# Two transformer layers with latent and grouped-query attention and routed experts

A Trainium2 kernel in raw Bass, and a series of changes to it. Each change is traced through the code, then its result is given.

Layer 0 uses latent attention and layer 1 grouped-query attention, and each is followed by a mixture of experts over 25 row tiles, some of them run in a loop with a runtime count. SP streams weights through a four-slot SBUF ring, whose order, slots and semaphore counts are fixed in `order` and `place`. The tensor engine multiplies and transposes into PSUM, the scalar engine does copies, exponentials, squares and the modulation rows, and the vector engine does norms, softmax scaling, routing and the residuals. Pool scatters rows to a DRAM table and gathers the experts' results back into the buffers `e_g`. Most working buffers are views of fixed arena offsets that are reused between phases, and only explicit semaphore counts order the engines.

## The inputs

The reference program's inputs, by name, type and shape:

~~~text
x_prompt: float32 [1, 128, 1024]
x_sample: float32 [1, 512, 1024]
cache_mla: float32 [1, 1, 128, 288]
cache_gqa: float32 [1, 1, 128, 2, 4, 64]
c: float32 [1, 1024]
c_ctx: float32 [1024]
ada_w: float32 [2, 1024, 6144]
ada_b: float32 [2, 6144]
norm_mix: float32 [2, 1024]
norm_ffn: float32 [2, 1024]
mla_w_dq: float32 [1, 1024, 384]
mla_q_norm: float32 [1, 384]
mla_w_uq: float32 [1, 384, 1536]
mla_w_dkv: float32 [1, 1024, 288]
mla_kv_norm: float32 [1, 256]
mla_w_uk: float32 [1, 256, 16, 64]
mla_w_uv: float32 [1, 256, 16, 64]
mla_w_o: float32 [1, 1024, 1024]
gqa_w_qkv: float32 [1, 1024, 1536]
gqa_q_norm: float32 [1, 64]
gqa_k_norm: float32 [1, 64]
gqa_w_o: float32 [1, 1024, 1024]
moe_w_group: float32 [2, 1024, 4]
moe_b_group: float32 [2, 4]
moe_w_expert: float32 [2, 1024, 16]
moe_b_expert: float32 [2, 16]
moe_w_gate: float32 [2, 16, 1024, 256]
moe_w_up: float32 [2, 16, 1024, 256]
moe_w_down: float32 [2, 16, 256, 1024]
final_norm: float32 [1024]
~~~

## The kernel

This version passes the check below. Parts that the changes do not touch are left out, as marked.

~~~python
from contextlib import ExitStack
import numpy as np
import concourse.bass as bass
from concourse import mybir
F32 = mybir.dt.float32
I32 = mybir.dt.int32
ALU = mybir.AluOpType
ACT = mybir.ActivationFunctionType
AX = mybir.AxisListType
ds = bass.ds
P = 128
D = 1024
KD = D // P
NTILE = 5
LAT = NTILE - 1
NKEYT = 6
KEYS = NKEYT * P
LKEYS = 5 * P
EPS = 1e-6
HEADS = 16
NOPE, ROPE, VD = 64, 32, 64
QD = NOPE + ROPE
QL, KVL = 384, 256
KV = KVL + ROPE
KVH, HD = 4, 64
NG, EPG = 4, 4
NE = NG * EPG
NR = NG + NE
FF = 256
TOK = NTILE * P
PAIRS = 2 * TOK
SLOT_TILES = (PAIRS - NE) // P + NE
GRID_W = 64
BANK = 512
SLOT = 4096
NSLOT = 4
ADA_ITEMS = 12
PARTS = ((0, 2), (2, 5), (5, 6))
PART_ENDS = (4, 10, 12)
NQ, NK = HEADS * HD, KVH * HD
SCALE = (QD ** -0.5, HD ** -0.5)
ROUNDS = (SLOT_TILES - 2) // 2
LOOPED = 2 * ROUNDS
MASKED = -3.0e38
C_ID, C_ONE, C_TRI, C_CM = 0, P, 2 * P, 3 * P
C_SM = C_CM + LAT * ROPE
C_CG = C_SM + LAT * ROPE
C_SG = C_CG + LAT * HD
C_R4 = C_SG + LAT * HD
C_TI = C_R4 + NG
C_RND = C_TI + SLOT_TILES
C_OV = C_RND + ROUNDS
C_END = C_OV + NTILE
MODV = 2 * KD
STATS = {"mix0": (0, 0), "ffn0": (1, 1), "mix1": (2, 3), "ffn1": (3, 4), "end": (4, 6)}
VB_COND, VB_QN, VB_END = 0, 16, 19
def bmid(ap, n):
    return ap.unsqueeze(1).broadcast_to([ap.shape[0], n, ap.shape[1]])
def blast(ap, n):
    return ap.unsqueeze(2).broadcast_to([ap.shape[0], ap.shape[1], n])
def split(ap, a):
    return ap.rearrange("p (a b) -> p a b", a=a)
A_HEADS = HEADS * KEYS + NKEYT * D + 3 * TOK
ARENA = A_HEADS + 5632 + QL
R_SH = 0
R_EX = R_SH + NTILE * (NG + 1)
R_W = R_EX + NTILE * (NG + 1)
R_FREE = R_W + 2 * NTILE
R_M = R_FREE + NTILE * (NG + NE + NG + NE + 2 * EPG + 4 + NG + 2 * EPG + 2 * NE)
MATRICES = (("dq", "dkv", "uk", "uv", "uq0", "uq1", "wo0", "wo1"), ("qkv0", "qkv1", "qkv2", "gwo0", "gwo1"))
def program(nc, ctx, A, O):
    def sb(name, cols, dt=F32):
        return ctx.enter_context(nc.sbuf_tensor(name, [P, cols], dt))
    def split_rows(ap):
        return ap.rearrange("p (a b) -> p a b", b=P)
    sems = {}
    def S(name, layer=None):
        key = name if layer is None else f"{name}_{layer}"
        if key not in sems:
            sems[key] = ctx.enter_context(nc.semaphore(key))
        return sems[key]
    const = sb("const", C_END)
    X = sb("X", NTILE * D)
# ... lines 84 to 91 left out
    rbias, rw = sb("rbias", 2 * NR), sb("rw", KD * NR)
    ring = sb("ring", NSLOT * SLOT)
    ssq, rstd, st = sb("ssq", NTILE), sb("rstd", NTILE), sb("st", 2 * NTILE)
    hst, hsum, hinv = sb("hst", HEADS), sb("hsum", HEADS), sb("hinv", HEADS)
# ... lines 96 to 99 left out
    ps = ctx.enter_context(nc.psum_tensor("ps", [P, 8 * BANK], F32))
    slots = nc.dram_tensor("slot_rows", (SLOT_TILES * P, D), F32).ap()
    modraw = [nc.dram_tensor(f"mod_raw{l}", (6, 2, D), F32).ap() for l in range(2)]
    modrow = [nc.dram_tensor(f"mod_rows{l}", (6, 2, D), F32).ap() for l in range(2)]
    ident, ones, tri = const[:, C_ID:C_ID + P], const[:, C_ONE:C_ONE + P], const[:, C_TRI:C_TRI + P]
    def bank(b, n=BANK, at=0):
        return ps[:, b * BANK + at:b * BANK + at + n]
    def ar(at, n):
        return arena[:, at:at + n]
    def xt(t):
        return X[:, ds(t * D, D)]
    m_kT, m_V, m_qlT = ar(0, HEADS * KEYS), ar(HEADS * KEYS, NKEYT * D), ar(A_HEADS - 3 * TOK, 3 * TOK)
    qT, Pb, PT = ar(A_HEADS, HEADS * P), ar(A_HEADS + 2048, 2 * LKEYS), ar(A_HEADS + 3328, 2 * LKEYS)
    oT, qls = ar(A_HEADS + 4608, D), ar(A_HEADS + 5632, QL)
    q_tok, q_cos, q_sin = ar(A_HEADS + 2048, HEADS * QD), ar(A_HEADS + 3584, 512), ar(A_HEADS + 4096, 512)
    m_ckvT, m_krT = ar(A_HEADS, 2 * KEYS), ar(A_HEADS + 2 * KEYS, KEYS)
    m_ql, m_key = ar(4 * D, 2 * QL), ar(5 * D, NKEYT * KV)
    m_junk, m_rope = ar(7 * D, D), ar(8 * D, 2 * ROPE)
    g_kT, g_V, g_qT = ar(0, KVH * KEYS), ar(3072, NKEYT * NK), ar(4608, 8 * TOK)
    g_qk, g_cache = ar(13824, 2 * (NQ + NK)), ar(18944, NK)
    g_a, g_b, g_junk = ar(16384, NQ + NK), ar(17664, NQ + NK), ar(19200, D)
    e_row, e_h, e_hT = ar(0, 4 * D), ar(4 * D, NTILE * D), ar(9 * D, 2 * D)
    e_junk, e_r = ar(11 * D, D), ar(12 * D, 1600)
    e_xs, e_xsT = ar(14000, 2 * D), ar(16048, 2 * D)
    e_sil, e_hid, e_hidT, e_y = ar(18096, 2 * FF), ar(18608, 2 * FF), ar(19120, 2 * FF), ar(19632, 2 * D)
    e_g = ar(21696, 4 * D)
    w_pair = e_r[:, R_W:R_W + 2 * NTILE]
    ffn_junk = ar(18432, D)
    mod_raw = (ar(9 * D, 2 * BANK), ar(19632, 2 * BANK))
    xn = [lambda t, o=o: ar(o + (t % 2) * D, D) for o in (0, 9728)]
    hT = [lambda t, o=o: ar(o + (2 + t % 2) * D, D) for o in (0, 9728)]
    def pbuf(h, n):
        return Pb[:, (h % 2) * LKEYS:(h % 2) * LKEYS + n]
    def ptbuf(h, n):
        return PT[:, (h % 2) * LKEYS:(h % 2) * LKEYS + n]
    def spair(h, n):
        return ps[:, (h % 2) * 2 * BANK:(h % 2) * 2 * BANK + n]
    def scores(h, keys):
        return split(spair(h, 2 * BANK), 2)[:, :, 0:keys // 2] if keys > P else split(spair(h, keys), 1)
    def oT_block(h):
        b = h // 2
        return ps[64 * (h % 2):64 * (h % 2) + 64, 6 * BANK + b * P:6 * BANK + (b + 1) * P]
    place, uses, order = {}, [0] * NSLOT, []
    def item(name):
        s = len(order) % NSLOT
        uses[s] += 1
        place[name] = (s, 32 * uses[s], len(order))
        order.append(name)
    def use_of(n):
        kind, l, t = order[n]
        if kind in ("gu", "dn"):
            return S("gu_done" if kind == "gu" else "y_done", l), t + 1
        if kind == "ada":
            return S("ada_made"), ADA_ITEMS * l + t + 1
        return S("ring_used"), sum(x[0] not in ("gu", "dn", "ada") for x in order[:n + 1])
    ada_first = ([(0, n) for n in range(PART_ENDS[1])], [(1, n) for n in range(PART_ENDS[0], PART_ENDS[1])])
    ada_ranks = [[(l, n) for n in range(PART_ENDS[1], PART_ENDS[2])] for l in range(2)]
    ada_routing = ([(1, n) for n in range(PART_ENDS[0])], [])
    for l in range(2):
        for a in ada_first[l]:
            item(("ada", *a))
        for n in MATRICES[l]:
            item((n, l, 0))
        for a in ada_ranks[l] + ada_routing[l]:
            item(("ada", *a))
        item(("gu", l, 0))
        for t in range(SLOT_TILES):
            if t + 1 < SLOT_TILES:
                item(("gu", l, t + 1))
            item(("dn", l, t))
    def slot_of(name, cols):
        s = place[name][0]
        return ring[:, s * SLOT:s * SLOT + cols]
    def wait_landed(pe, name, more=0, less=0):
        s, v, _ = place[name]
        pe.wait_ge(S(f"ring_landed{s}"), more + (v - less))
    def rounds_needed(eng, l):
        eng.wait_ge(S("routed", l), 1)
        return eng.value_load(rounds[0:1, 0:1], min_val=1, max_val=ROUNDS)
    def tiles_before(l, it):
        return it + NTILE * l
    rows_of = {"dq": A["mla_w_dq"][0], "dkv": A["mla_w_dkv"][0], "uk": A["mla_w_uk"], "uv": A["mla_w_uv"],
               "uq": A["mla_w_uq"][0], "wo": A["mla_w_o"][0], "qkv": A["gqa_w_qkv"][0], "gwo": A["gqa_w_o"][0]}
    cols_of = {"dq": (QL, 0), "dkv": (KV, 0), "uk": (D, 0), "uv": (D, 0), "uq0": (768, 0), "uq1": (768, 768)}
    for n in (*MATRICES[0], *MATRICES[1]):
        cols_of.setdefault(n, (BANK, BANK * int(n[-1]) if n[-1].isdigit() else 0))
    first_inputs = [(vecb[0:VB_END, :], A["vec_b"]), (const[:], A["const"])]
    inputs = [(X[:, 0:D], A["x_prompt"][0]), (split(X[:, D:], LAT), A["x_sample"][0].rearrange("(t p) n -> p t n", p=P)),
# ... lines 188 to 196 left out
    def _(sp):
        def free(n, R=None):
            if n < NSLOT:
                return
            kind, l, t = order[n - NSLOT]
            if kind not in ("gu", "dn"):
                sp.wait_ge(*use_of(n - NSLOT))
                return
            sp.wait_ge(S("gu_done" if kind == "gu" else "y_done", l), R * 2 + (t - LOOPED + 1))
            sp.nop().then_inc(S("slots_used"), 1)
            with sp.Fori(0, ROUNDS) as i:
                with sp.If(i >= R):
                    sp.nop().then_inc(S(f"ring_landed{n % NSLOT}"), 32)
        def load(name, src, cols, off, R=None):
            s, _, n = place[name]
            free(n, R)
            kk = src.shape[0] // P
            w = split(ring[:, s * SLOT:s * SLOT + kk * cols], kk)
            src = src.rearrange("(k p) n -> p k n", p=P)
            ha = (kk + 1) // 2
            sp.dma_start(w[:, 0:ha], src[:, 0:ha, off:off + cols]).then_inc(S(f"ring_landed{s}"), 16)
            sp.dma_start(w[:, ha:kk], src[:, ha:kk, off:off + cols]).then_inc(S(f"ring_landed{s}"), 16)
        def load_gu(l, t, e):
            s = place[("gu", l, t)][0]
            w = split(ring[:, s * SLOT:(s + 1) * SLOT], KD)
            for m, name in enumerate(("moe_w_gate", "moe_w_up")):
                src = A[name][l][ds(e, 1)].rearrange("e (k p) n -> p (e k) n", p=P)
                sp.dma_start(w[:, :, m * FF:(m + 1) * FF], src).then_inc(S(f"ring_landed{s}"), 16)
        def load_dn(l, t, e):
            s = place[("dn", l, t)][0]
            w = split(ring[:, s * SLOT:s * SLOT + 2 * D], 2)
            src = A["moe_w_down"][l][ds(e, 1)].rearrange("e (k p) n -> p (e k) n", p=P)
            for k in range(2):
                sp.dma_start(w[:, k:k + 1], src[:, k:k + 1]).then_inc(S(f"ring_landed{s}"), 16)
        def load_rows(l, t, u, used=None):
            if used is not None:
                sp.wait_ge(S("xs_used", l), used)
            sp.dma_start(e_xs[:, (u % 2) * D:(u % 2 + 1) * D], slots[ds(t * P, P), :]).then_inc(S(f"xs_landed{u % 2}", l), 16)
        def expert_of(t):
            return sp.value_load(expert[0:1, ds(t, 1)], min_val=0, max_val=NE - 1)
        def load_ada(items, R=None):
            for l, n in items:
                load(("ada", l, n), A["ada_w"][l], BANK, n * BANK, R)
        R = None
        for l in range(2):
            load_ada(ada_first[l], R)
            for n in MATRICES[l]:
                load((n, l, 0), rows_of[n.rstrip("012")], *cols_of[n])
            load_ada(ada_ranks[l] + ada_routing[l])
            R = rounds_needed(sp, l)
            sp.wait_ge(S("rows_scattered", l), 16 * 2 * NTILE)
            load_rows(l, 0, 0)
            load_rows(l, 1, 1)
            e = expert_of(0)
            sp.wait_ge(S("ada_made"), 2 * ADA_ITEMS if l else ADA_ITEMS + PART_ENDS[0])
            load_gu(l, 0, e)
            def turn(t, u, before=None):
                e, e_next = expert_of(t), expert_of(t + 1)
                if u:
                    sp.wait_ge(S("gu_done", l), t)
                load_gu(l, u + 1, e_next)
                if u + 2 < SLOT_TILES:
                    load_rows(l, t + 2, u, t + 1)
                if u >= 2:
                    sp.wait_ge(S("y_done", l), t - 1 if before is None else before)
                load_dn(l, u, e)
            for t in range(2):
                turn(t, t)
            with sp.Fori(1, ROUNDS) as i:
                with sp.If(i < R):
                    for u in range(2):
                        turn(i * 2 + u, u + 2)
            before = sp.value_load(rounds[0:1, 1:2], min_val=1, max_val=LOOPED - 1)
            for t in range(LOOPED, SLOT_TILES - 1):
                turn(R * 2 + (t - LOOPED), t, before if t == LOOPED else R * 2 + (t - LOOPED - 1))
            e = expert_of(R * 2 + (SLOT_TILES - 1 - LOOPED))
            sp.wait_ge(S("y_done", l), R * 2 + (SLOT_TILES - 2 - LOOPED))
            load_dn(l, SLOT_TILES - 1, e)
        for t in range(NTILE):
            sp.wait_ge(S("y_ready"), t + 1)
            dst = O[0][0] if t == 0 else O[1][0, (t - 1) * P:t * P, :]
            sp.dma_start(dst, e_h[:, t * D:(t + 1) * D]).then_inc(S("results_stored"), 16)
        sp.wait_ge(S("results_stored"), 16 * NTILE)
    @block.gpsimd
    def _(pool):
        pool.memset(zeros[:], 0.0).then_inc(S("zero_made"), 1)
        pool.wait_ge(S("zero_made"), 1)
        pool.wait_ge(S("ada_made"), PART_ENDS[1])
        for t in range(SLOT_TILES):
            pool.dma_start(split_rows(slots[t * P:(t + 1) * P, :]), bmid(zeros[:], KD)).then_inc(S("table_zeroed"), 16)
        pool.wait_ge(S("table_zeroed"), 16 * SLOT_TILES)
        pool.wait_ge(S("turned_out", 0), NKEYT)
        pool.wait_ge(S("state_stored", 0), 16)
        nc.gpsimd.tensor_copy(split(m_kT[64:96, :], HEADS), bmid(m_krT[64:96, :], HEADS)).then_inc(S("rope_keys"), 1)
        for l in range(2):
            pool.wait_ge(S("routed", l), 1)
            for t in range(NTILE):
                for c in range(2):
                    pool.indirect_dma_start(
                        slots, bass.IndirectOffsetOnAxis(ap=slot_i[:, 2 * t + c:2 * t + c + 1], axis=0),
                        e_h[:, t * D:(t + 1) * D], None).then_inc(S("rows_scattered", l), 16)
            pool.wait_ge(S("rows_scattered", l), 16 * 2 * NTILE)
            pool.wait_ge(S("last_stored"), 32 * (l + 1))
            for t in range(NTILE):
                if t >= 2:
                    pool.wait_ge(S("combined", l), t - 1)
                for c in range(2):
                    pool.indirect_dma_start(
                        e_g[:, (2 * (t % 2) + c) * D:(2 * (t % 2) + c + 1) * D], None, slots,
                        bass.IndirectOffsetOnAxis(ap=slot_i[:, 2 * t + c:2 * t + c + 1], axis=0))\
                        .then_inc(S(f"gathered{t % 2}", l), 16)
    @block.scalar
    def _(act):
        for dst, src in first_inputs:
            act.dma_start(dst, src).then_inc(S("first_inputs"), 16)
        for dst, src in inputs:
            act.dma_start(dst, src).then_inc(S("inputs"), 16)
        act.wait_ge(S("cols_ready"), 1)
        act.activation(cond[:], colb[:, VB_COND:VB_COND + 2 * KD], ACT.Silu).then_inc(S("cond_ready"), 1)
        def square(t, junk):
            act.activation(junk, xt(t), ACT.Square, accum_out=ssq[:, t:t + 1]).then_inc(S("squared"), 1)
            act.drain()
        def root(name, a, b, batch=0):
            n = STATS[name][1] + batch + 1
            act.wait_ge(S("mean"), n)
            act.activation(st[:, NTILE + a:NTILE + b], st[:, a:b], ACT.Sqrt).then_inc(S("root"), 1)
        def mod_out(items):
            for l, n in items:
                g = ADA_ITEMS * l + n
                act.wait_ge(S("ada_made"), g + 1)
                if g >= 2:
                    act.wait_ge(S(f"mod_raw_out{n % 2}"), 16 * (g // 2))
                raw = mod_raw[g >= PART_ENDS[1]][0:2, (n % 2) * BANK:(n % 2 + 1) * BANK]
                act.activation(raw, bank(4 + n % 2)[0:2, :], ACT.Copy).then_inc(S("ada_out"), 1)
                act.wait_ge(S("ada_out"), g + 1)
                half = slice((n % 2) * BANK, (n % 2 + 1) * BANK)
                act.dma_start(modraw[l][n // 2, :, half], raw).then_inc(S(f"mod_raw_out{n % 2}"), 16)
        def mod_part(l, part):
            a, b = PARTS[part]
            for half in range(2):
                act.wait_ge(S(f"mod_raw_out{half}"), 16 * (ADA_ITEMS // 2 * l + b))
            if part == 1:
                act.wait_ge(S("mod_cols"), l + 1)
            rows = MODV * (b - a)
            act.dma_start(modt[0:rows, :], modraw[l][a:b].rearrange("c v (k p) -> (c v k) p", p=P)).then_inc(S("mod_landed"), 16)
            at = (6 * l + a) * MODV
            act.dma_start(mod_vec[0:rows, :], A["vec_m"][at:at + rows]).then_inc(S("mod_landed"), 16)
            if part:
                act.wait_ge(S("mod_ready"), 3 * l + part + 1)
                act.dma_start(modrow[l][a:b].rearrange("c v (k p) -> (c v k) p", p=P), modt[0:rows, :]).then_inc(S("mod_stored"), 16)
                act.wait_ge(S("mod_stored"), 16 * (2 * l + part))
        def rows_in(dst, l, c, v, sem):
            act.dma_start(dst, modrow[l][c, v:v + 1, :].broadcast_to([P, D])).then_inc(sem, 16)
        def scale(l, t):
            if t == 0:
                act.wait_ge(S("weighted"), l + 1)
            act.wait_ge(S(f"gathered{t % 2}", l), 32 * (t // 2 + 1))
            a = e_g[:, 2 * (t % 2) * D:(2 * (t % 2) + 1) * D]
            act.activation(a, a, ACT.Copy, scale=w_pair[:, t:t + 1]).then_inc(S("scaled"), 1)
        def heads(l, it, keys, before_end=None):
            past = tiles_before(l, it)
            def out(half):
                act.wait_ge(S("pv_done"), past * HEADS + (half + 1) * 8)
                act.activation(oT[:, half * BANK:(half + 1) * BANK], bank(6 + half), ACT.Copy).then_inc(S("oT_ready"), 1)
            for h in range(HEADS + 2):
                if h >= 2:
                    j = h - 2
                    act.wait_ge(S("p_turned"), past * HEADS + j + 1)
                    if j >= 2:
                        act.wait_ge(S("pv_done"), past * HEADS + j - 1)
                    act.activation(ptbuf(j, keys), ps[:, 4 * BANK:4 * BANK + keys], ACT.Copy).then_inc(S("pt_ready"), 1)
                if h < HEADS:
                    act.wait_ge(S("max_ready"), past * HEADS + h + 1)
                    act.activation(split(pbuf(h, keys), 2 if keys > P else 1), scores(h, keys), ACT.Exp, bias=hst[:, h:h + 1],
                                   accum_out=hsum[:, h:h + 1]).then_inc(S("exp_ready"), 1)
                if h == 12:
                    out(0)
                if h == 13 and before_end:
                    before_end()
            out(1)
        def early_squares(l):
            act.wait_ge(S("mix_out"), tiles_before(l, LAT))
            for t in range(LAT):
                square(t, ffn_junk)
        def experts(l):
            for v in range(2):
                for n, c in ((0, 4), (1, 3)):
                    rows_in(e_row[:, (2 * v + n) * D:(2 * v + n + 1) * D], l, c, v, S("rows_e", l))
            act.dma_start(split(rw[:], KD)[:, :, 0:NG], A["moe_w_group"][l].rearrange("(k p) n -> p k n", p=P))\
                .then_inc(S("router_landed", l), 16)
            act.dma_start(split(rw[:], KD)[:, :, NG:NR], A["moe_w_expert"][l].rearrange("(k p) n -> p k n", p=P))\
                .then_inc(S("router_landed", l), 16)
            root(f"ffn{l}", 0, LAT)
            def hT_out(t):
                act.wait_ge(S("h_turned", l), t + 1)
                if t >= 2:
                    act.wait_ge(S("logits", l), t - 1)
                act.activation(e_hT[:, (t % 2) * D:(t % 2 + 1) * D], ps[:, 0:D], ACT.Copy).then_inc(S("hT_out", l), 1)
            hT_out(0)
            act.wait_ge(S("mix_out"), tiles_before(l, NTILE))
            square(LAT, ffn_junk)
            root(f"ffn{l}", LAT, NTILE, 1)
            for t in range(1, NTILE):
                hT_out(t)
            mod_out(ada_ranks[l])
            act.wait_ge(S("shifted", l), 1)
            act.activation(r_ex, r_sh, ACT.Exp).then_inc(S("r_exp", l), 1)
            mod_out(ada_routing[l])
            mod_part(l, 2)
            for v in range(2):
                rows_in(gate_rows[:, v * D:(v + 1) * D], l, 5, v, S("gates_m", l))
            if l == 0:
                mod_part(1, 0)
            def sil(t, u):
                act.wait_ge(S("gu_done", l), t + 1)
                act.activation(e_sil[:, (u % 2) * FF:(u % 2 + 1) * FF], bank(2 + u % 2, FF), ACT.Silu).then_inc(S("sil_ready", l), 1)
            def y_out(t, u, r, last=False):
                act.wait_ge(S("y_done", l), t + 1)
                act.wait_ge(S(f"y_stored{u % 2}", l), r * 16 + 16)
                y = e_y[:, (u % 2) * D:(u % 2 + 1) * D]
                act.activation(y, ps[:, 6 * BANK:8 * BANK], ACT.Copy).then_inc(S("y_out", l), 1)
                act.wait_ge(S("y_out", l), t + 2)
                stored = S("last_stored") if last else S(f"y_stored{u % 2}", l)
                act.dma_start(slots[ds(t * P, P), :], y).then_inc(stored, 16)
            act.drain().then_inc(S("y_out", l), 1)
            for b in range(2):
                act.drain().then_inc(S(f"y_stored{b}", l), 16)
            R = rounds_needed(act, l)
            sil(0, 0)
            with act.Fori(0, ROUNDS) as i:
                with act.If(i < R):
                    for u in range(2):
                        sil(i * 2 + (u + 1), u + 1)
                        y_out(i * 2 + u, u, i)
            for k in range(SLOT_TILES - LOOPED):
                if k + 1 < SLOT_TILES - LOOPED:
                    sil(R * 2 + (k + 1), k + 1)
                y_out(R * 2 + k, k, R + k // 2, k >= SLOT_TILES - LOOPED - 2)
        r_sh, r_ex = e_r[:, R_SH:R_SH + NTILE * (NG + 1)], e_r[:, R_EX:R_EX + NTILE * (NG + 1)]
        mod_out(ada_first[0][:2])
        act.wait_ge(S("inputs"), 16 * len(inputs))
        for t in range(NTILE):
            square(t, m_junk)
            if t == 2:
                mod_out(ada_first[0][2:3])
        root("mix0", 0, NTILE)
        def turned_m(t):
            j = t if t > 0 else 5 if t == 0 else 0
            act.wait_ge(S("turned", 0), t + 2)
            if t >= 0:
# ... lines 447 to 450 left out
            act.activation(m_krT[64:96, j * P:(j + 1) * P], ps[0:ROPE, 5 * BANK + 2 * P:5 * BANK + 3 * P], ACT.Copy)\
                .then_inc(S("turned_out", 0), 1)
        mod_out(ada_first[0][3:PART_ENDS[0]])
        mod_part(0, 0)
        mod_out(ada_first[0][PART_ENDS[0]:])
        mod_part(0, 1)
        for v in range(2):
            rows_in(gate_rows[:, v * D:(v + 1) * D], 0, 2, v, S("gates_a", 0))
        turned_m(-1)
        for t in range(NTILE):
# ... lines 461 to 465 left out
            if t == 0:
                act.wait_ge(S("proj_out", 0), 1)
                act.dma_start(O[2][0, 0], m_key[:, 5 * KV:6 * KV]).then_inc(S("state_stored", 0), 16)
            else:
                turned_m(t - 1)
        turned_m(NTILE - 1)
# ... lines 472 to 479 left out
        def ql(it):
            act.activation(split(qls, 3), split(m_qlT, 3)[:, :, ds(it * P, P)], ACT.Copy).then_inc(S("ql_ready"), 1)
        def q_stage(it):
            act.wait_ge(S("q_made"), it + 1)
            act.activation(split(q_tok, 4), split(ps[:, 0:4 * BANK], 4)[:, :, 0:4 * QD], ACT.Copy, scale=SCALE[0])\
                .then_inc(S("q_out"), 1)
            act.wait_ge(S("q_turned"), it + 1)
            act.activation(qT[0:QD, 0:D], ps[0:QD, 0:D], ACT.Copy).then_inc(S("q_ready", 0), 1)
        ql(0)
        q_stage(0)
        heads(0, 0, P, lambda: ql(1))
        q_stage(1)
        with act.Fori(0, LAT - 1) as i:
            heads(0, i + 1, LKEYS, lambda: ql(i + 2))
            q_stage(i + 2)
        heads(0, LAT, LKEYS, lambda: early_squares(0))
        experts(0)
        act.wait_ge(S("last_stored"), 32)
        scale(0, 0)
        scale(0, 1)
        mod_out(ada_first[1][:1])
        for t in range(NTILE):
            if t + 2 < NTILE:
                scale(0, t + 2)
            act.wait_ge(S("combined", 0), t + 1)
            square(t, ar(0, D))
            if t == 1:
                mod_out(ada_first[1][1:2])
        root("mix1", 0, NTILE)
        mod_out(ada_first[1][2:])
        act.dma_start(g_V[:, 0:NK], A["cache_gqa"][0, 0, :, 1].rearrange("t h d -> t (h d)")).then_inc(S("cache_landed"), 16)
        act.dma_start(g_cache, A["cache_gqa"][0, 0, :, 0].rearrange("t h d -> t (h d)")).then_inc(S("cache_landed"), 16)
        mod_part(1, 1)
        for v in range(2):
            rows_in(gate_rows[:, v * D:(v + 1) * D], 1, 2, v, S("gates_a", 1))
        def turned_g(t):
            j = t if t > 0 else 5 if t == 0 else 0
            act.wait_ge(S("turned", 1), t + 2)
            if t >= 0:
                act.activation(split(g_qT, 8)[:, :, t * P:(t + 1) * P], split(ps[:, 5 * BANK:7 * BANK], 8), ACT.Copy,
                               scale=SCALE[1])
            for half in range(2):
                last = act.activation(split(g_kT[half * HD:(half + 1) * HD, :], KVH)[:, :, j * P:(j + 1) * P],
                                      split(bank(7)[0:HD, :], KVH), ACT.Copy)
            last.then_inc(S("turned_out", 1), 1)
        turned_g(-1)
        for t in range(NTILE):
            act.wait_ge(S("projected", 1), t + 1)
            if t >= 2:
                act.wait_ge(S("turned", 1), t)
            act.activation(g_qk[:, (t % 2) * (NQ + NK):(t % 2 + 1) * (NQ + NK)], ps[:, 2 * BANK:2 * BANK + NQ + NK], ACT.Copy)
            j = t if t > 0 else 5
            act.activation(g_V[:, j * NK:(j + 1) * NK], bank(4, NK, NK), ACT.Copy).then_inc(S("proj_out", 1), 1)
            act.wait_ge(S("proj_mean", 1), t + 1)
            act.activation(pst[:, 40:60], pst[:, 20:40], ACT.Sqrt).then_inc(S("proj_root", 1), 1)
            if t == 0:
                act.wait_ge(S("qk_ready"), 1)
                act.dma_start(O[3][0, 0, :, 0].rearrange("t h d -> t (h d)"), g_qk[:, NQ:NQ + NK]).then_inc(S("state_stored", 1), 16)
                act.wait_ge(S("proj_out", 1), 1)
                act.dma_start(O[3][0, 0, :, 1].rearrange("t h d -> t (h d)"), g_V[:, 5 * NK:6 * NK]).then_inc(S("state_stored", 1), 16)
            else:
                turned_g(t - 1)
                if t == 1:
                    act.wait_ge(S("state_stored", 1), 32)
        turned_g(NTILE - 1)
        def q_stage_g(it):
            act.activation(split(qT[:, 0:D], 8), split(g_qT, 8)[:, :, ds(it * P, P)], ACT.Copy).then_inc(S("q_ready", 1), 1)
# ... lines 547 to 558 left out
        for t in range(NTILE):
            act.wait_ge(S("combined", 1), t + 1)
            square(t, e_junk)
            if t + 2 < NTILE:
# ... lines 563 to 565 left out
    def _(dve):
        def settle():
            dve.drain()
# ... lines 569 to 590 left out
        def norm(l, t):
            if t >= 2:
                dve.wait_ge(S("n_turned", l), t - 1)
            nc.vector.tensor_scalar(xn[l](t), xt(t), rstd[:, t:t + 1], None, ALU.mult).then_inc(S("xn_ready", l), 1)
        def mod_cols(l, t):
            v = 0 if t == 0 else 1
            dve.wait_ge(S("n_turned", l), t + 1)
            if t >= 2:
                dve.wait_ge(S("projected", l), t - 1)
            for k in range(KD):
                at = 2 * MODV * l + KD * v + k
                last = nc.vector.tensor_scalar(hT[l](t)[:, k * P:(k + 1) * P], ps[:, k * P:(k + 1) * P],
                                               modc[:, at + MODV:at + MODV + 1], modc[:, at:at + 1], ALU.mult, ALU.add)
            last.then_inc(S("hT_ready", l), 1)
        def rope(out0, out1, cs, sn):
            nc.vector.tensor_tensor(out0, cs[..., 0], sn[..., 1], ALU.subtract)
            return nc.vector.tensor_tensor(out1, sn[..., 0], cs[..., 1], ALU.add)
        def residual(l, it, kind):
            dve.wait_ge(S("mixed"), tiles_before(l, it) + 1)
            mix = ps[:, 6 * BANK:8 * BANK]
            nc.vector.tensor_tensor(mix, mix, gate_rows[:, kind * D:(kind + 1) * D], ALU.mult)
            settle()
            nc.vector.tensor_tensor(xt(it), xt(it), mix, ALU.add).then_inc(S("mix_out"), 1)
        def heads(l, it, keys, last_mix=None):
            past = tiles_before(l, it)
            for h in range(HEADS + 1):
                if h == 2 and last_mix:
                    last_mix()
                if h < HEADS:
                    dve.wait_ge(S("scored"), past * HEADS + h + 1)
                    nc.vector.tensor_reduce(hst[:, h:h + 1], scores(h, keys), AX.XY, ALU.max, negate=True)\
                        .then_inc(S("max_ready"), 1)
                if 0 <= h - 1 < HEADS:
                    j = h - 1
                    dve.wait_ge(S("exp_ready"), past * HEADS + j + 1)
                    nc.vector.reciprocal(hinv[:, j:j + 1], hsum[:, j:j + 1])
                    settle()
                    nc.vector.tensor_scalar(pbuf(j, keys), pbuf(j, keys), hinv[:, j:j + 1], None, ALU.mult)\
                        .then_inc(S("p_ready"), 1)
        dve.wait_ge(S("inputs"), 16 * len(inputs))
        row_stats("mix0", 0, NTILE)
        def post_m(t):
# ... lines 633 to 656 left out
        def post_g(t):
            W = NQ + NK
# ... lines 659 to 731 left out
        def routing(l):
            r4 = const[:, C_R4:C_R4 + NG]
            n = [R_FREE]
            def new(cols):
                n[0] += cols
                return e_r[:, n[0] - cols:n[0]]
            def op(ins):
                settle()
                return ins
# ... lines 741 to 758 left out
            def first_max(oh, v, m):
                op(nc.vector.tensor_reduce(m, split(v, T5), AX.X, ALU.max))
                op(nc.vector.tensor_tensor(split(sc4, T5), split(v, T5), blast(m, NG), ALU.is_equal))
                op(nc.vector.tensor_tensor(split(sc4, T5), split(sc4, T5), bmid(r4, T5), ALU.mult))
                op(nc.vector.tensor_reduce(mx, split(sc4, T5), AX.X, ALU.max))
                op(nc.vector.tensor_tensor(split(oh, T5), split(sc4, T5), blast(mx, NG), ALU.is_equal))
# ... lines 765 to 795 left out
            op(nc.vector.tensor_tensor(cs, c2, nt, ALU.subtract))
            nc.vector.tensor_scalar(need, const[:, C_RND:C_RND + ROUNDS], c2[:, NE - 1:NE], None, ALU.is_lt)
            nc.vector.tensor_reduce(te1, split(te, SLOT_TILES), AX.X, ALU.add)
            op(nc.vector.tensor_scalar(cs, cs, float(P), None, ALU.mult))
            op(nc.vector.tensor_tensor(split(t80, T5), split(bank(3, T5 * NE), T5), bmid(cs, T5), ALU.add))
            op(nc.vector.tensor_tensor(M1, M1, t80, ALU.mult))
# ... lines 802 to 806 left out
            nc.vector.tensor_reduce(rnd, need, AX.X, ALU.add)
            op(nc.vector.tensor_scalar(te1, te1, float(NE - 1), None, ALU.min))
            nc.vector.tensor_copy(slot_i[:], place_)
            nc.vector.tensor_copy(rounds[:, 0:1], rnd)
# ... lines 811 to 818 left out
        def experts(l):
            row_stats(f"ffn{l}", 0, LAT)
            dve.wait_ge(S("rows_e", l), 16 * 4)
            dve.wait_ge(S("pv_done"), tiles_before(l, NTILE) * HEADS)
            for t in range(NTILE):
                if t == LAT:
                    residual(l, LAT, 1)
                    row_stats(f"ffn{l}", LAT, NTILE, 1)
                v = 0 if t == 0 else 1
                h = e_h[:, t * D:(t + 1) * D]
                nc.vector.scalar_tensor_tensor(h, xt(t), rstd[:, t:t + 1], e_row[:, 2 * v * D:(2 * v + 1) * D], ALU.mult, ALU.mult)
                settle()
                nc.vector.tensor_tensor(h, h, e_row[:, (2 * v + 1) * D:(2 * v + 2) * D], ALU.add).then_inc(S("h_ready", l), 1)
            routing(l)
            modulation(l, 2)
            if l == 0:
                modulation(1, 0)
            def xsT(t, u):
                dve.wait_ge(S("xs_used", l), t + 1)
                nc.vector.tensor_copy(e_xsT[:, (u % 2) * D:(u % 2 + 1) * D], ps[:, 0:D]).then_inc(S("xsT_ready", l), 1)
            def hid(t, u):
                dve.wait_ge(S("sil_ready", l), t + 1)
                c = slice((u % 2) * FF, (u % 2 + 1) * FF)
                nc.vector.tensor_tensor(e_hid[:, c], bank(2 + u % 2, FF, FF), e_sil[:, c], ALU.mult).then_inc(S("hid_ready", l), 1)
            def hidT(t, u):
                dve.wait_ge(S("hid_turned", l), t + 1)
                nc.vector.tensor_copy(e_hidT[:, (u % 2) * FF:(u % 2 + 1) * FF], bank(4, FF)).then_inc(S("hidT_ready", l), 1)
            xsT(0, 0)
            hid(0, 0)
            xsT(1, 1)
            R = rounds_needed(dve, l)
            with dve.Fori(0, ROUNDS) as i:
                with dve.If(i < R):
                    for u in range(2):
                        hidT(i * 2 + u, u)
                        xsT(i * 2 + (u + 2), u)
                        hid(i * 2 + (u + 1), u + 1)
            for k in range(SLOT_TILES - LOOPED):
                hidT(R * 2 + k, k)
                if k + 2 < SLOT_TILES - LOOPED:
                    xsT(R * 2 + (k + 2), k)
                if k + 1 < SLOT_TILES - LOOPED:
                    hid(R * 2 + (k + 1), k + 1)
        def combine(l, t):
            if t == 0:
                dve.wait_ge(S("gates_m", l), 32)
            dve.wait_ge(S("scaled"), NTILE * l + t + 1)
            a, b = (e_g[:, (2 * (t % 2) + c) * D:(2 * (t % 2) + c + 1) * D] for c in range(2))
            v = 0 if t == 0 else 1
            nc.vector.scalar_tensor_tensor(a, b, w_pair[:, NTILE + t:NTILE + t + 1], a, ALU.mult, ALU.add)
            settle()
            nc.vector.tensor_tensor(a, a, gate_rows[:, v * D:(v + 1) * D], ALU.mult)
            settle()
            nc.vector.tensor_tensor(xt(t), xt(t), a, ALU.add).then_inc(S("combined", l), 1)
        def final(t):
            row_stats("end", t, t + 1, t)
            nc.vector.scalar_tensor_tensor(e_h[:, t * D:(t + 1) * D], xt(t), rstd[:, t:t + 1], e_row[:, 0:D], ALU.mult, ALU.mult)\
                .then_inc(S("y_ready"), 1)
        experts(0)
        for t in range(NTILE):
            combine(0, t)
        row_stats("mix1", 0, NTILE)
        projection(1, post_g)
        dve.wait_ge(S("gates_a", 1), 32)
        attend(1, lambda it: None)
        experts(1)
        dve.wait_ge(S("final_landed"), 16)
# ... lines 886 to 891 left out
    def _(pe):
        mm = nc.tensor.matmul
        def turn(out, in_, rows=P):
            return nc.tensor.transpose(out, in_, ident[0:rows, 0:rows])
        pe.wait_ge(S("first_inputs"), 16 * len(first_inputs))
        turn(bank(7, VB_END), vecb[0:VB_END, :], VB_END).then_inc(S("cols_turned"), 1)
        def ada(items):
# ... lines 899 to 907 left out
        def turn_mods(l):
            pe.wait_ge(S("mod_ready"), 3 * l + 1)
            turn(bank(6, 2 * MODV), modt[0:2 * MODV, :], 2 * MODV).then_inc(S("mod_turned"), 1)
        def turn_tile(l, t):
            pe.wait_ge(S("xn_ready", l), t + 1)
            if t:
                pe.wait_ge(S("hT_ready", l), t)
            for k in range(KD):
                last = turn(ps[:, k * P:(k + 1) * P], xn[l](t)[:, k * P:(k + 1) * P])
            last.then_inc(S("n_turned", l), 1)
# ... lines 918 to 928 left out
        def mix(l, it, half):
# ... lines 930 to 933 left out
            if half:
                last.then_inc(S("mixed"), 1)
        def heads(l, it, keys, score_of, v_of, last_mix=None):
            past = tiles_before(l, it)
            g = past * HEADS
            first = 5 if keys == P else 0
            w = keys // 2 if keys > P else keys
            for n in range(HEADS + 3):
                if n == 2 and last_mix:
                    last_mix()
                if n < HEADS:
                    if n >= 2:
                        pe.wait_ge(S("exp_ready"), g + n - 1)
                    q, k = score_of(n)
                    for c in range(keys // w):
                        at = first * P + c * w
                        last = mm(scores(n, keys)[:, c], q, k[:, at:at + w], start=True, stop=True)
                    last.then_inc(S("scored"), 1)
                if 0 <= n - 2 < HEADS:
                    h = n - 2
                    pe.wait_ge(S("p_ready"), g + h + 1)
                    if h:
                        pe.wait_ge(S("pt_ready"), g + h)
                    for j in range(keys // P):
                        last = turn(ps[:, 4 * BANK + j * P:4 * BANK + (j + 1) * P], pbuf(h, keys)[:, j * P:(j + 1) * P])
                    last.then_inc(S("p_turned"), 1)
                if n >= 3:
                    h = n - 3
                    pe.wait_ge(S("pt_ready"), g + h + 1)
                    if h == 0 and not (isinstance(past, int) and past == 0):
                        pe.wait_ge(S("mix_out"), past)
                    for j in range(keys // P):
                        last = mm(oT_block(h), v_of(h, first + j), ptbuf(h, keys)[:, j * P:(j + 1) * P],
                                  start=j == 0, stop=j == keys // P - 1)
                    last.then_inc(S("pv_done"), 1)
# ... lines 969 to 989 left out
        def used(n):
            pe.drain().then_inc(S("ring_used"), n)
# ... lines 992 to 1006 left out
        def turn_keys_g(t):
            W = NQ + NK
# ... lines 1009 to 1050 left out
        for j in range(NKEYT):
            if j >= 2:
                pe.wait_ge(S("v_odd" if j % 2 else "v_even"), j // 2)
            for n in range(2):
                for k in range(2):
# ... lines 1056 to 1085 left out
        def experts(l):
# ... lines 1087 to 1105 left out
            M = e_r[:, R_M:R_M + NTILE * NE]
# ... lines 1107 to 1113 left out
            R = rounds_needed(pe, l)
            def turn_rows(t, u, r):
                pe.wait_ge(S(f"xs_landed{u % 2}", l), r * 16 + 16)
                for k in range(KD):
                    last = turn(ps[:, k * P:(k + 1) * P], e_xs[:, (u % 2) * D + k * P:(u % 2) * D + (k + 1) * P])
                last.then_inc(S("xs_used", l), 1)
# ... lines 1120 to 1127 left out
            def turn_hid(t, u):
                pe.wait_ge(S("hid_ready", l), t + 1)
                for k in range(2):
                    last = turn(bank(4, P, k * P), e_hid[:, (u % 2) * FF + k * P:(u % 2) * FF + (k + 1) * P])
                last.then_inc(S("hid_turned", l), 1)
# ... lines 1133 to 1164 left out
        def score_g(h):
            half = slice(64 * (h % 2), 64 * (h % 2) + 64)
            return qT[half, (h // 2) * P:(h // 2 + 1) * P], g_kT[half, (h // 4) * KEYS:(h // 4 + 1) * KEYS]
        attend(1, lambda it: None, lambda it: pe.wait_ge(S("q_ready", 1), it + 1), score_g,
               lambda h, j: g_V[:, j * NK + (h // 4) * HD:j * NK + (h // 4 + 1) * HD])
        used(2)
# ... lines 1171 to 1190 left out
def kernel(**inputs):
# ... lines 1192 to 1209 left out
    A = {n: nc.dram_tensor(f"in_{n}", x.shape, mybir.dt.from_np(x.dtype), kind="ExternalInput").ap() for n, x in lay.items()}
    shapes = ((1, P, D), (1, LAT * P, D), (1, 1, P, KV), (1, 1, P, 2, KVH, HD))
    O = [nc.dram_tensor(f"out_{i}", s, F32, kind="ExternalOutput").ap() for i, s in enumerate(shapes)]
# ... lines 1213 to 1217 left out
~~~

## The check

Each version is built for the chip and then run in the instruction-level simulator with its race detector on. The run must end, and the outputs must be finite and agree with the reference within bounds. A version can fail by a data race (a PSUM bank conflict among them), a semaphore race, a deadlock, NaN or inf, wrong values, a read of memory that it has not written, or a refusal by the build. The simulator fills memory that was never written with NaN and refuses most reads of bytes that still belong to an earlier tile.

## Change 1, to the kernel above

~~~diff
--- before.py
+++ after.py
@@ -117,12 +117,12 @@
     m_junk, m_rope = ar(7 * D, D), ar(8 * D, 2 * ROPE)
     g_kT, g_V, g_qT = ar(0, KVH * KEYS), ar(3072, NKEYT * NK), ar(4608, 8 * TOK)
     g_qk, g_cache = ar(13824, 2 * (NQ + NK)), ar(18944, NK)
-    g_a, g_b, g_junk = ar(16384, NQ + NK), ar(17664, NQ + NK), ar(19200, D)
+    g_a, g_b = ar(16384, NQ + NK), ar(17664, NQ + NK)
     e_row, e_h, e_hT = ar(0, 4 * D), ar(4 * D, NTILE * D), ar(9 * D, 2 * D)
     e_junk, e_r = ar(11 * D, D), ar(12 * D, 1600)
     e_xs, e_xsT = ar(14000, 2 * D), ar(16048, 2 * D)
     e_sil, e_hid, e_hidT, e_y = ar(18096, 2 * FF), ar(18608, 2 * FF), ar(19120, 2 * FF), ar(19632, 2 * D)
-    e_g = ar(21696, 4 * D)
+    e_g = [ar(at, 2 * D) for at in (21696, 21696 + 2 * D, 14000, 14000 + 2 * D)]
     w_pair = e_r[:, R_W:R_W + 2 * NTILE]
     ffn_junk = ar(18432, D)
     mod_raw = (ar(9 * D, 2 * BANK), ar(19632, 2 * BANK))
@@ -298,13 +298,13 @@
             pool.wait_ge(S("rows_scattered", l), 16 * 2 * NTILE)
             pool.wait_ge(S("last_stored"), 32 * (l + 1))
             for t in range(NTILE):
-                if t >= 2:
-                    pool.wait_ge(S("combined", l), t - 1)
+                if t >= 4:
+                    pool.wait_ge(S("combined", l), t - 3)
                 for c in range(2):
                     pool.indirect_dma_start(
-                        e_g[:, (2 * (t % 2) + c) * D:(2 * (t % 2) + c + 1) * D], None, slots,
+                        e_g[t % 4][:, c * D:(c + 1) * D], None, slots,
                         bass.IndirectOffsetOnAxis(ap=slot_i[:, 2 * t + c:2 * t + c + 1], axis=0))\
-                        .then_inc(S(f"gathered{t % 2}", l), 16)
+                        .then_inc(S(f"gathered{t % 4}"), 16)
     @block.scalar
     def _(act):
         for dst, src in first_inputs:
@@ -350,8 +350,8 @@
         def scale(l, t):
             if t == 0:
                 act.wait_ge(S("weighted"), l + 1)
-            act.wait_ge(S(f"gathered{t % 2}", l), 32 * (t // 2 + 1))
-            a = e_g[:, 2 * (t % 2) * D:(2 * (t % 2) + 1) * D]
+            act.wait_ge(S(f"gathered{t % 4}"), 32 * (2 * l + t // 4 + 1 if t % 4 == 0 else l + 1))
+            a = e_g[t % 4][:, 0:D]
             act.activation(a, a, ACT.Copy, scale=w_pair[:, t:t + 1]).then_inc(S("scaled"), 1)
         def heads(l, it, keys, before_end=None):
             past = tiles_before(l, it)
@@ -495,18 +495,19 @@
         heads(0, LAT, LKEYS, lambda: early_squares(0))
         experts(0)
         act.wait_ge(S("last_stored"), 32)
+        mod_out(ada_first[1][:1])
         scale(0, 0)
+        mod_out(ada_first[1][1:2])
         scale(0, 1)
-        mod_out(ada_first[1][:1])
         for t in range(NTILE):
             if t + 2 < NTILE:
                 scale(0, t + 2)
             act.wait_ge(S("combined", 0), t + 1)
             square(t, ar(0, D))
-            if t == 1:
-                mod_out(ada_first[1][1:2])
+            if t in (0, 2):
+                mod_out(ada_first[1][2 + t // 2:3 + t // 2])
         root("mix1", 0, NTILE)
-        mod_out(ada_first[1][2:])
+        mod_out(ada_first[1][4:])
         act.dma_start(g_V[:, 0:NK], A["cache_gqa"][0, 0, :, 1].rearrange("t h d -> t (h d)")).then_inc(S("cache_landed"), 16)
         act.dma_start(g_cache, A["cache_gqa"][0, 0, :, 0].rearrange("t h d -> t (h d)")).then_inc(S("cache_landed"), 16)
         mod_part(1, 1)
@@ -863,7 +864,7 @@
             if t == 0:
                 dve.wait_ge(S("gates_m", l), 32)
             dve.wait_ge(S("scaled"), NTILE * l + t + 1)
-            a, b = (e_g[:, (2 * (t % 2) + c) * D:(2 * (t % 2) + c + 1) * D] for c in range(2))
+            a, b = e_g[t % 4][:, 0:D], e_g[t % 4][:, D:2 * D]
             v = 0 if t == 0 else 1
             nc.vector.scalar_tensor_tensor(a, b, w_pair[:, NTILE + t:NTILE + t + 1], a, ALU.mult, ALU.add)
             settle()
~~~

This change gives `e_g` four buffers, two of them at 14000 and 16048, drops the layer from the `gathered` semaphores, moves some of layer 1's `mod_out` calls earlier, and removes `g_junk`. Two things are to be checked: whether every access to `e_xs` and `e_xsT` is finished before a gather writes `e_g[2]` or `e_g[3]`, and whether each `gathered` threshold in `scale` equals the count its tile's gathers reach.

`e_g[2]` spans 14000 to 16048 and `e_g[3]` 16048 to 18096, exactly `e_xs` and `e_xsT`. Pool gathers only after `last_stored` reaches `32 * (l + 1)`. With `LOOPED` at 22, the stores for k = 1 and 2 add that 32. The scalar engine reaches them after `sil` of tile 2R+2 has waited for `gu_done` at 2R+3, and the last `y_out` waits for `y_done` at 2R+3. `turn_rows` reads `e_xs` after `xs_landed`, ahead of the products that `gu_done` counts, which read the transpose that `xsT` put in `e_xsT`, and the Trainium skill's TensorE page states that matmuls complete in program order. Nothing still touches either buffer.

Each tile has two gathers of 16, so 32. `gathered0` serves tiles 0 and 4 and is awaited at 32, 64, 96 and 128; the other three serve one tile a layer, awaited at 32 and 64. Tile 4 refills `e_g[0]` after `combined` reaches 1, which follows the wait for tile 0's 32, so counts do not mix. The `mod_out` slices [:1], [1:2], [2:3], [3:4] and [4:] take all six items in order.

Verdict: it passes the check.

Result: the version passed the check.

## Change 2, to the kernel above

~~~diff
--- before.py
+++ after.py
@@ -117,7 +117,7 @@
     m_junk, m_rope = ar(7 * D, D), ar(8 * D, 2 * ROPE)
     g_kT, g_V, g_qT = ar(0, KVH * KEYS), ar(3072, NKEYT * NK), ar(4608, 8 * TOK)
     g_qk, g_cache = ar(13824, 2 * (NQ + NK)), ar(18944, NK)
-    g_a, g_b, g_junk = ar(16384, NQ + NK), ar(17664, NQ + NK), ar(19200, D)
+    g_a, g_b = ar(16384, NQ + NK), ar(17664, NQ + NK)
     e_row, e_h, e_hT = ar(0, 4 * D), ar(4 * D, NTILE * D), ar(9 * D, 2 * D)
     e_junk, e_r = ar(11 * D, D), ar(12 * D, 1600)
     e_xs, e_xsT = ar(14000, 2 * D), ar(16048, 2 * D)
@@ -495,18 +495,19 @@
         heads(0, LAT, LKEYS, lambda: early_squares(0))
         experts(0)
         act.wait_ge(S("last_stored"), 32)
+        mod_out(ada_first[1][:1])
         scale(0, 0)
+        mod_out(ada_first[1][1:2])
         scale(0, 1)
-        mod_out(ada_first[1][:1])
         for t in range(NTILE):
             if t + 2 < NTILE:
                 scale(0, t + 2)
             act.wait_ge(S("combined", 0), t + 1)
             square(t, ar(0, D))
-            if t == 1:
-                mod_out(ada_first[1][1:2])
+            if t in (0, 2):
+                mod_out(ada_first[1][2 + t // 2:3 + t // 2])
         root("mix1", 0, NTILE)
-        mod_out(ada_first[1][2:])
+        mod_out(ada_first[1][4:])
         act.dma_start(g_V[:, 0:NK], A["cache_gqa"][0, 0, :, 1].rearrange("t h d -> t (h d)")).then_inc(S("cache_landed"), 16)
         act.dma_start(g_cache, A["cache_gqa"][0, 0, :, 0].rearrange("t h d -> t (h d)")).then_inc(S("cache_landed"), 16)
         mod_part(1, 1)
~~~

This change removes the name `g_junk` and spreads layer 1's first `mod_out` calls differently around `scale(0, 0)`, `scale(0, 1)` and the loop of squares. Two things are to be checked: whether the slices of `ada_first[1]` passed to `mod_out` cover every item once and in order, and whether `ada_made` can reach each awaited count without work that the scalar engine issues later.

`ada_first[1]` holds items 4 to 9 of layer 1, so `g` runs from 16 to 21. The calls take [:1], then [1:2], then at t = 0 [2:3], at t = 2 [3:4], and finally [4:]: 16, 17, 18, 19, then 20 and 21. Earlier calls made 10, 2 and 4 copies, so `ada_out` stands at 16 and each wait for `g + 1` follows the Copy that supplies it.

The six loads have ring places 74 to 79. `free` makes the first four wait for `y_done` or `gu_done` of layer 0's last tiles, at most 2R+3, which the scalar engine passed in `sil` and `y_out`. The last two wait for `ada_made` at 17 and 18. Results alternate between banks 4 and 5, so item `g` displaces item `g - 2`, whose Copy is earlier on the scalar queue. No awaited count needs a later `scale` or square. The rows written at 19632 overlap `e_y`, but `last_stored` at 32 has already been awaited, so both stored halves are out.

Verdict: it passes the check.

Result: the version passed the check.

## Change 3, on top of change 2

~~~diff
--- before.py
+++ after.py
@@ -117,7 +117,7 @@
     m_junk, m_rope = ar(7 * D, D), ar(8 * D, 2 * ROPE)
     g_kT, g_V, g_qT = ar(0, KVH * KEYS), ar(3072, NKEYT * NK), ar(4608, 8 * TOK)
     g_qk, g_cache = ar(13824, 2 * (NQ + NK)), ar(18944, NK)
-    g_a, g_b = ar(16384, NQ + NK), ar(17664, NQ + NK)
+    g_a, g_b, g_junk = ar(16384, NQ + NK), ar(17664, NQ + NK), ar(19200, D)
     e_row, e_h, e_hT = ar(0, 4 * D), ar(4 * D, NTILE * D), ar(9 * D, 2 * D)
     e_junk, e_r = ar(11 * D, D), ar(12 * D, 1600)
     e_xs, e_xsT = ar(14000, 2 * D), ar(16048, 2 * D)
@@ -495,10 +495,9 @@
         heads(0, LAT, LKEYS, lambda: early_squares(0))
         experts(0)
         act.wait_ge(S("last_stored"), 32)
+        scale(0, 0)
+        scale(0, 1)
         mod_out(ada_first[1][:1])
-        scale(0, 0)
-        mod_out(ada_first[1][1:2])
-        scale(0, 1)
         for t in range(NTILE):
             if t + 2 < NTILE:
                 scale(0, t + 2)
~~~

This change restores the name `g_junk` and puts `scale(0, 0)` and `scale(0, 1)` ahead of `mod_out(ada_first[1][:1])`, with the loop of squares following directly. Two things are to be checked: whether the two `scale` calls can complete before any of these `mod_out` calls, and whether the `mod_out` calls take every item of `ada_first[1]` in order, so that `ada_out` reaches each awaited `g + 1`.

`scale(0, 0)` and `scale(0, 1)` each wait for 32 on the `gathered` semaphore of their tile. Pool issues those gathers after `last_stored` at 32, a count the scalar engine has itself passed, and `if t >= 2` keeps `combined` out of tiles 0 and 1. Neither call takes anything from these `mod_out` calls, so both can complete first.

`ada_first[1]` holds `g` = 16 to 21. The calls now take [:1], then [2:3] at t = 0, [3:4] at t = 2, and [4:]. The slice [1:2], `g` = 17, goes to none of them. `ada_out` enters at 10 + 2 + 4 = 16, and the Copy for 16 makes it 17.

At t = 0 item 18 comes next. It uses bank 4, already emptied by item 16's Copy, and `mod_raw_out0` has its 144 from nine even items. Its Copy makes `ada_out` 18, and `act.wait_ge(S("ada_out"), g + 1)` then needs 19. The next Copy stands behind that wait on the same queue, so the scalar engine waits on itself forever.

Verdict: it deadlocks.

Result: the version deadlocked.

~~~text
DeadlockException: Deadlock detected!
simulate(): machine quiescent with 38 timeline(s) still parked — deadlock:
  Core 0: ACT waits for an instruction of its own.
  The program has branches, so an instruction said to be still to come may never run.
  Core 0: ACT is stuck at I-1830 (DMACopy, kernel.py:333): ada_out (Sem139) is 18 and must be >= 19. ACT I-1843 (Activation, kernel.py:330) would add 1, but comes 8 instructions after this w
~~~
